# A change to a kernel

A Trainium2 kernel in raw Bass. Each change is traced through the code before it is run; then its result is given, and at the end why.

## The inputs

From the reference program:

~~~python
D_MODEL = 1024
BATCH = 1
SEQ = 256
DEPTH = 2
HEAD_DIM = 64
N_HEADS = 4
MIX_WIDTH = N_HEADS * HEAD_DIM
N_MIXERS = 4
ROPE_THETA = 500000.0
ROPE_FRACTION_DEN = 4
Q_BLOCK = 128
SPARSE_Q_BLOCK = 32
DIFF_DIM = HEAD_DIM // 2
MOBA_BLOCK = 256
MOBA_TOPK = 3
NSA_CMP_LEN = 32
NSA_CMP_STRIDE = 16
NSA_SLC_BLOCK = 64
NSA_TOPN = 16
NSA_WINDOW = 512
NSA_KV_DIM = HEAD_DIM
FFN_HIDDEN = -(-8 * D_MODEL // (3 * 256)) * 256
NEG_INF = -1e30
BIG = 1e30
RMS_EPS = 1e-6
IN_SPLITS = (MIX_WIDTH,) * 10 + (NSA_KV_DIM,) * 6 + (3 * N_HEADS,)
IN_COLS = sum(IN_SPLITS)
kernel_name = "hybrid_gated_sparse_attention_trunk"
_drawn_inputs = setup_inputs
def setup_inputs(seed: int = 0) -> dict:
    key = jax.random.key(seed)
    ks = jax.random.split(key, 21)
    D, L = D_MODEL, DEPTH
    def nrm(k, shape, scale):
        return jax.random.normal(k, shape, jnp.float32) * scale
    def gain(k, shape):
        return 1.0 + nrm(k, shape, 0.05)
    return {
        "x": nrm(ks[0], (BATCH, SEQ, D), 1.0),
        "attn_norm_g": gain(ks[1], (L, D)),
        "w_in": nrm(ks[2], (L, D, IN_COLS), D ** -0.5),
        "diff_qn_g": gain(ks[3], (L, DIFF_DIM)),
        "diff_kn_g": gain(ks[4], (L, DIFF_DIM)),
        "diff_lam": nrm(ks[5], (L, 4, DIFF_DIM), 0.1),
        "diff_subln_g": gain(ks[6], (L, HEAD_DIM)),
        "moba_qn_g": gain(ks[7], (L, HEAD_DIM)),
        "moba_kn_g": gain(ks[8], (L, HEAD_DIM)),
        "nsa_qn_g": gain(ks[9], (L, HEAD_DIM)),
        "nsa_kn_g": gain(ks[10], (L, 3, NSA_KV_DIM)),
        "nsa_cmp_pe": nrm(ks[11], (L, 2, NSA_CMP_LEN, NSA_KV_DIM), 0.1),
        "nsa_cmp_w": nrm(ks[12], (L, 2, NSA_CMP_LEN * NSA_KV_DIM, NSA_KV_DIM), (NSA_CMP_LEN * NSA_KV_DIM) ** -0.5),
        "w_gate": nrm(ks[13], (L, N_MIXERS, D, D), D ** -0.5),
        "b_gate": nrm(ks[14], (L, N_MIXERS, D), 0.01),
        "w_branch": nrm(ks[15], (L, N_MIXERS, MIX_WIDTH, D), MIX_WIDTH ** -0.5),
        "w_out": nrm(ks[16], (L, D, D), D ** -0.5),
        "ffn_norm_g": gain(ks[17], (L, D)),
        "w_ffn_gate": nrm(ks[18], (L, D, FFN_HIDDEN), D ** -0.5),
        "w_ffn_up": nrm(ks[19], (L, D, FFN_HIDDEN), D ** -0.5),
        "w_ffn_down": nrm(ks[20], (L, FFN_HIDDEN, D), FFN_HIDDEN ** -0.5),
    }
def setup_inputs(seed=0):
    import zlib
    import numpy as np
    out = dict(_drawn_inputs(seed))
    spreads = {}
    factors = {'moba_qn_g': 8.0, 'moba_kn_g': 8.0, 'nsa_qn_g': 6.484, 'nsa_kn_g': 7.597, 'b_gate': 8.0}
    for name, (base, spread) in spreads.items():
        noise = np.random.default_rng([zlib.crc32(name.encode()), seed]).standard_normal(out[name].shape)
        drawn = base * np.exp(spread * noise) if base else spread * noise
        out[name] = __import__('jax').numpy.asarray(drawn.astype(out[name].dtype))
    for name, factor in factors.items():
        out[name] = (out[name] * factor).astype(out[name].dtype)
    return out
~~~

## The kernel

This version passes the check below. Parts that the changes do not touch are left out, as marked.

~~~python
import math
from contextlib import ExitStack
import numpy as np
from concourse import mybir
ALU = mybir.AluOpType
ACT = mybir.ActivationFunctionType
AX = mybir.AxisListType
F32 = mybir.dt.float32
F32R = mybir.dt.float32r
BF16 = mybir.dt.bfloat16
U16 = mybir.dt.uint16
P = 128
SEQ, D_MODEL, DEPTH = 256, 1024, 2
NT = SEQ // P
KT = D_MODEL // P
H, HD = 4, 64
MIX = H * HD
DD = HD // 2
IN_COLS = 10 * MIX + 6 * HD + 3 * H
FFN = 2816
FC = 256
NC = 512
CMP_LEN, CMP_STRIDE, NCMP = 32, 16, 15
EPS = 1e-6
NEG = -1e30
SBQ, SBV, DFQ, DFK, DFV, MBQ, MBK, MBV, NSQ = (MIX * i for i in (0, 2, 3, 4, 5, 6, 7, 8, 9))
NKC = 10 * MIX
NKS, NVS, NKW, NVW, NGT = (NKC + HD * i for i in (2, 3, 4, 5, 6))
G_DQ, G_DK, G_MQ, G_MK, G_NQ, G_KC, G_KS, G_KW, G_SUB = 0, 32, 64, 128, 192, 256, 320, 384, 448
C_ID, C_RS, C_R32, C_R64, C_CM, C_CZ, C_RC, C_REP, C_MK, C_END = 0, 128, 512, 544, 608, 640, 672, 704, 832, 1216
N_IN, N_GATE, N_FFN, N_DOWN = -(-IN_COLS // NC), 8, FFN // FC, FFN // P // 2
CHUNKS = ([("in", g, q) for g in range(N_IN) for q in range(4)]
# ... lines 33 to 38 left out
NCH = len(CHUNKS)
POOL_ADDS = (1, 0), (2, 0), (3, 0), (1, 1), (2, 1)
U_GATE, U_BR, U_OUT, U_FFN, U_DOWN = (next(n for n, c in enumerate(CHUNKS) if c[0] == k)
                                      for k in ("gate", "branch", "out", "ffn", "down"))
RESULTS = ([("proj", g) for g in range(N_IN)] + [("zg", g) for g in range(N_GATE)]
           + [("merge", (i, c)) for c in range(2) for i in range(4)] + [("xadd", ("out", c)) for c in range(2)]
           + [("act", j) for j in range(N_FFN)] + [("xadd", ("down", c)) for c in range(2)])
def bank_pair(l, step):
    return 2 * ((l * len(RESULTS) + RESULTS.index(step)) % 2)
EARLY = (-4, -3)
WARM_UP = 12
RAW, WR, LEAD = 4, 4, 2
STATS_0 = 3
TURNS = [("A", 0), ("A", 1), ("C", 0), ("C", 1), ("D", 0), ("D", 1), ("D", 2), ("D", 3)]
TURN_P = (21, 22, 43, 47, 52, 53, 55, 56)
TURN_AT = {33: "C", 40: "D"} | {CHUNKS.index(("ffn", j, 3)) + 9: j for j in range(N_FFN)}
def in_cols(g):
    return min(NC, IN_COLS - g * NC)
PLAN = {
    "stats": 1, "stats_f": 3, "lambda": 15, "x": (0, 0, 1, 2), "f": (-2, -1, 2, 3), "m": (-1, -1, 2, 3),
    "sig": (49, 53, 57, 57), "o": (22, 45, 48, 58), "subln": 40, "prep": (13, 18, 25), "ngate": 25, "Aq": 6,
    "Ak": 7, "Asm": (9, 9), "ssig": 10, "sscan": (11, 12), "smul": (12, 13),
    "Apdeal": (13, 13), "brs": 14, "Apjoin": (18, 19), "Apv": (21, 21), "Bq": 19, "Bk": 20,
    "Bsm": (21, 21, 27, 27), "Bp": (21, 24, 27, 29), "Bpt": (24, 27, 29, 32), "Bpv": (27, 29, 33, 35), "Bo": 36,
    "Cdeal": 24, "Cjoin": 30, "Csm": (35, 35), "Cp": (35, 38), "Cpdeal": (36, 39), "Cpjoin": (41, 45), "Cpv": (46, 46), "Dc": 27,
    "cbuild": 29, "ck": 31, "cks": 31, "cv": 31, "kcprep": 32, "kct": 37, "cr": 35, "cs": 39, "cp": 39,
    "cpt": 43, "cpv": 51, "Ddeal": 31, "Djoin": 35, "Dsm": (42, 42, 46, 46), "Dp": (42, 42, 46, 47),
    "Dpdeal": (43, 43, 47, 48), "Dpjoin": (49, 50, 53, 54), "Dpv": (52, 52, 57, 57),
}
PAIRS = {"A": 2, "B": 4, "C": 2, "D": 4}
MAPS = {"A": 0, "B": 4, "C": 0, "D": 0}
def own_transpose(step):
    return step[0] != "pair" or step[1][0] != "o" or step[1][1] == 1
def out_step(mixer):
    return ("o", mixer) if mixer == "B" else ("pair", ("o", "ABCD".index(mixer)))
def maps_of(mixer, n):
    if mixer == "B":
        rows = [slice(64 * (n % 2) + 32 * i, 64 * (n % 2) + 32 * i + 32) for i in range(2)]
        return 1, [(r, n // 2, 2 + n // 2) for r in rows]
    rows = [slice(64 * i, 64 * i + 64) for i in range(2)]
    if mixer == "D":
        return 1, [(r, n // 2, 2 + n % 2) for r in rows]
    return 0, [(r, n, 2 + n) for r in rows]
RANK = {
    "x0": 0, "f0": 0, "m0": 0, "proj": 4, "zg": 4, "merge": 2, "xadd": 0.5, "act": 4,
    "split": 5, "Dp": 6, "cpv": 3.5, "sig": 4.5, "Cpv": 3, "cbuild": 1.5, "kct": 2,
    "x": 0.5, "Bpv": 4.5, "ck": 1, "cv": 1.5, "cs": 3.5, "prep": 0.5, "Csm": 3, "Dpv": 4.5,
    "lambda": 2.5, "stats": 1.5, "subln": 6, "Bsm": 4, "Bpt": 6, "ngate": 1.5, "Cp": 3.5, "kcprep": 2, "f": 4,
    "Bp": 5.5, "smul": 2, "Apdeal": 0.2,
}
def steps():
    at = {u: [] for u in range(NCH + 2)}
    def put(u, *step):
        at[u].append(step)
    for kp in range(KT // 2):
        put(PLAN["x"][kp], "pair", ("x", kp))
# ... lines 95 to 103 left out
        for kind in ("deal", "join"):
# ... lines 105 to 111 left out
        for m in range(MAPS[mixer]):
            for kind in ("pt", "pv"):
                put(PLAN[mixer + kind][m], kind, (mixer, m))
    put(PLAN["Bo"], "o", "B")
    for kp in range(KT // 2):
        put(PLAN["o"][kp], "pair", ("o", kp))
    for n in range(2):
        put(PLAN["sscan"][n], "sscan", n)
        put(PLAN["smul"][n], "smul", n)
    for kind in ("ssig", "brs", "lambda", "subln", "ngate", "cbuild", "ck", "cv", "cks", "kcprep", "kct", "cr", "cs", "cp", "cpt", "cpv"):
        put(PLAN[kind], kind, None)
    for g in range(N_GATE):
        put(U_GATE + 4 * g + 4, "zg", g)
    for i in range(4):
        put(PLAN["sig"][i], "sig", i)
        for c in range(2):
            put(U_BR + 4 * c + i + 1, "merge", (i, c))
    for c in range(2):
        put(CHUNKS.index(("out", 3, c)) + 1, "xadd", ("out", c))
# ... lines 131 to 133 left out
        for n, kind in ((0, "act"), (0, "hdeal"), (3, "hjoin"), (6, "split")):
            put(done + n, kind, j)
    return {u: sorted(s, key=rank) for u, s in at.items()}
def name_of(step):
    kind, a = step
    if kind == "pair":
        return a[0] if a[0] in "oh" or a[1] else a[0] + "0"
    if kind in ("sm", "p", "pt", "pv", "pdeal", "pjoin"):
        return a[0] + kind
    return kind
def rank(step):
    return RANK.get(name_of(step), 4)
STEPS = steps()
# ... lines 147 to 150 left out
    now = STEPS[u]
    if l == 0:
        late = ("stats", "x")
        now = sorted([s for s in now if s != late] + [late] * (u == STATS_0), key=rank)
# ... lines 155 to 160 left out
ORDER = [s for u in range(NCH + 1) for s in STEPS[u]]
def keys(*kinds):
    return [s for s in ORDER if s[0] in kinds]
class Events:
    def __init__(self, sem, order, absent=0):
        self.sem, self.order, self.count, self.absent = sem, order, absent, absent
        self.place = {k: n for n, k in enumerate(order)}
    def at(self, layer, key):
        return layer * len(self.order) + self.place[key] + 1 - self.absent
    def now(self, key):
        assert self.order[self.count % len(self.order)] == key, (key, self.order[self.count % len(self.order)])
        self.count += 1
        return self.sem
TP, OB, S0, S1, IDLE = range(5)
def second(step):
    kind, a = step
    return kind == "sm" and a[1] % 2 == 1 and PLAN[a[0] + "sm"][a[1]] == PLAN[a[0] + "sm"][a[1] - 1]
SLOT = {s: u for u in range(NCH + 1) for s in STEPS[u]}
def result_at(u):
    kind, a, b = CHUNKS[u]
    return RESULTS.index({"in": ("proj", a), "gate": ("zg", a)}[kind])
IDLE_USES = [s for s in ORDER if second(s)]
IDLE_OF = {s: RESULTS[result_at(SLOT[s]) + 1] for s in IDLE_USES}
def banks_of(step):
    kind, a = step
    if second(step):
        return (IDLE,)
    if kind == "pair":
        if a[0] == "o":
            return (TP,) if a[1] == 1 else (OB,)
        return ((TP, S0, S1, OB)[a[1]],)
    if kind in ("qk", "pt", "kct", "cpt", "cr", "cks"):
        return (TP,)
    if kind == "sm":
        return (S0, S1)
    if kind in ("ck", "cs"):
        return (S0,)
    if kind == "cv":
        return (S1,)
    if kind == "o":
        return (OB,)
    return ()
def reader_of(step):
    kind, a = step
    by_dve = kind in ("pair", "sm", "cs", "cv", "cr", "o")
    return "dve" if by_dve else "act"
BANK_STEPS = [s for s in ORDER if banks_of(s)]
BANK_USES = {b: [s for s in BANK_STEPS if b in banks_of(s)] for b in range(4)}
def e_of(step):
    kind, a = step
    mixer, n = a
    first = 4 + 2 * n if mixer == "D" and n < 2 else 2 * (n % 2)
    return (first, first + 1), ("pt" if mixer == "B" else "pdeal", (mixer, n))
E_STEPS = keys("sm")
def pt_slots(step):
    kind, a = step
    if kind == "pjoin":
        return 2 * (a[1] % 2), 2 * (a[1] % 2) + 1
    return (a[1],)
PT_USES = [[s for s in keys("pt", "pjoin") if s[1][0] != "A" and slot in pt_slots(s)] for slot in range(4)]
def pv_step(s):
    return ("pv", s[1])
def trunk_kernel(nc, x, x_t, w_in, w_gate, w_branch, w_out, w_ffn, w_ffn_down,
                 norm_g, gains, lam, cmp_pe, cmp_w, b_gate, const, out):
    with ExitStack() as ctx:
        def sem(name):
            return ctx.enter_context(nc.semaphore(name))
        base = nc.sbuf_base + (-nc.sbuf_base) % 64
        top = [base]
        def place(name, shape, dt, at=None):
            size = int(np.prod(shape[1:])) * (2 if dt in (BF16, U16) else 4)
            offset = top[0] if at is None else at
            if at is None:
                top[0] += size + (-size) % 32
            return nc.alloc_sbuf_tensor_at(name, shape, dt, offset=offset)
# ... lines 236 to 267 left out
        cw = place("cw", [P, 2, CMP_STRIDE, HD], F32)
# ... lines 269 to 278 left out
        kct = place("kct", [P, 2, 16], F32)
# ... lines 280 to 284 left out
        cblk = place("cblk", [P, 2, CMP_STRIDE, 32], F32)
        vblk = place("vblk", [P, H, HD], F32)
        cst = place("cst", [P, C_END], F32)
# ... lines 288 to 290 left out
        lamb = place("lamb", [P, 4, DD], F32)
        rot_at = top[0]
        rot1 = place("rot1", [P, 256], F32)
        rot2 = place("rot2", [P, 256], F32)
        kdup = place("kdup", [P, NT, 4, HD], F32)
        kcs = place("kcs", [P, 2, HD], F32)
        epsb = place("epsb", [P, 1], F32)
        csc = place("csc", [P, NT, H, 16], F32)
        cpb = place("cpb", [P, NT, H, 32], F32)
        vcs = place("vcs", [P, HD], F32)
        kpart = place("kpart", [P, HD], F32)
        osq = place("osq", [P, NT, MIX], F32, at=rot_at)
        rot_l = place("rot_l", [P, 2 * DD], F32)
        small = place("small", [P, 256], F32)
        kcsq = place("kcsq", [16, 2, HD], F32)
        assert top[0] <= nc.sbuf_usable_end, top[0] - nc.sbuf_usable_end
        sm = lambda a, n: small[:, a:a + n]
        xss, xr = sm(0, 2), {"x": sm(2, 2), "f": sm(4, 2)}
        half = sm(8, 32)
        ss, rs = sm(40, 32), sm(72, 32)
# ... lines 311 to 320 left out
        acc = [ctx.enter_context(nc.psum_tensor(f"acc{i}", [P, NC], F32)) for i in range(4)]
        att = ctx.enter_context(nc.psum_tensor("att", [P, 4, NC], F32))
# ... lines 323 to 350 left out
        att_done = Events(sem("att_done"), att_keys, absent=KT // 2)
        assert all(s[1][0] == "x" for s in att_keys[:KT // 2])
        read_act = Events(sem("att_read_act"), [s for s in BANK_STEPS if reader_of(s) == "act"])
        read_dve = Events(sem("att_read_dve"), [s for s in BANK_STEPS if reader_of(s) == "dve"])
# ... lines 355 to 385 left out
        def chunk(l, u):
            return l * NCH + u
# ... lines 388 to 401 left out
        def turned(l, what):
            if what in ("C", "D"):
                return 16 * NT * (2 * l + "CD".index(what) + 1)
            return 16 * NT * (l * len(range(what % 2, N_FFN, 2)) + what // 2 + 1)
        def p_buffer(k):
            return k if k < 2 else 2 + k % 2
        def p_turned(l, step):
            k = TURNS.index(step)
            return 16 * (len(TURNS) // 2 * l + k // 2 + 1)
        def raw_value(n):
            return 16 * (n // RAW + 1)
        def width(u):
            return in_cols(CHUNKS[u][1]) if CHUNKS[u][0] == "in" else NC
        def previous(l, uses, step):
            n = uses.index(step)
            return (l, uses[n - 1]) if n else ((l - 1, uses[-1]) if l else None)
        def e_free(engine, l, step):
            mine = e_of(step)[0]
            uses = [s for s in E_STEPS if set(e_of(s)[0]) & set(mine)]
            for e in mine:
                prev = previous(l, [s for s in uses if e in e_of(s)[0]], step)
                if prev:
                    free = e_of(prev[1])[1]
                    ev = pdealt if free[0] == "pdeal" else att_done
                    engine.wait_ge(ev.sem, ev.at(prev[0], free))
        def e_map(e):
            return eb[:, e, :] if e < 4 else eb_more[:, e - 4, :]
        def score_bank(l, step, i):
            return acc[bank_pair(l, IDLE_OF[step]) + i] if second(step) else att[:, S0 + i, :]
# ... lines 431 to 433 left out
            def load_chunk(n):
                l, u = divmod(n, NCH)
                if n >= RAW:
                    sp.wait_ge(s_lo, n - RAW + 1)
                for src, cols in weight(l, u):
                    src = src if CHUNKS[u][0] == "ffn" else src.rearrange("(k p) n -> p k n", p=P)
                    sp.dma_start(w_raw[:, n % RAW, :, cols], src).then_inc(s_raw[n % RAW], 16)
            def turn(l, mixer):
                sp.wait_ge(dealt.sem, dealt.at(l, ("deal", mixer)))
                prev = previous(l, keys("join"), ("join", mixer))
                if prev:
                    sp.wait_ge(joined.sem, joined.at(*prev))
                for t in range(NT):
                    sp.dma_start_transpose(halves_t[:, t, :, :, :].rearrange("p s m q -> p (s m) q"),
                                           halves_in[:, t, :, :].rearrange("p s c -> p (s c)")).then_inc(s_turn, 16)
            def turn_hid(l, j):
                sp.wait_ge(hid_dealt.sem, hid_dealt.at(l, ("hdeal", j)))
                if j > 1:
                    sp.wait_ge(hid_joined.sem, hid_joined.at(l, ("hjoin", j - 2)))
                for t in range(NT):
                    sp.dma_start_transpose(hid_halves_t[:, j % 2, t, :, :, :].rearrange("p s k q -> p (s k) q"),
                                           hid_halves[:, j % 2, t, :, :].rearrange("p s c -> p (s c)")
                                           ).then_inc(s_hturn[j % 2], 16)
            def turn_p(l, step):
                k = TURNS.index(step)
                sp.wait_ge(pdealt.sem, pdealt.at(l, ("pdeal", step)))
                if k > 1:
                    sp.wait_ge(pjoined.sem, pjoined.at(l, ("pjoin", TURNS[k - 2])))
                sp.dma_start_transpose(p_halves_t[p_buffer(k)][:, :, :, :].rearrange("p i s (b q) -> p (i s b) q", q=P),
                                       p_halves[p_buffer(k)][:, :, :, :].rearrange("p i s c -> p (i s c)")
                                       ).then_inc(s_pturn[k % 2], 16)
            def load_xt(kp):
                sp.dma_start(xt_raw[:, 2 * kp:2 * kp + 2, :], x_t[:, 2 * kp:2 * kp + 2, :]).then_inc(s_xt[kp], 16)
# ... lines 467 to 506 left out
                        sp.wait_ge(read_dve.sem, read_dve.at(l, ("pair", ("f", KT // 2 - 1))))
# ... lines 508 to 517 left out
        def _(pe):
            def bank_free(l, step):
                for b in banks_of(step):
                    if b == IDLE:
                        n = RESULTS.index(IDLE_OF[step]) - 2
                        before = RESULTS[n]
                        ev = proj_out if before[0] == "proj" else dve_acc
                        pe.wait_ge(ev.sem, ev.at(l, before))
                        if IDLE_USES.index(step):
                            before = IDLE_USES[IDLE_USES.index(step) - 1]
                            ev = read_dve if second(before) else read_act
                            pe.wait_ge(ev.sem, ev.at(l, before))
                        continue
                    prev = previous(l, BANK_USES[b], step)
                    if prev:
                        ev = read_dve if reader_of(prev[1]) == "dve" else read_act
                        pe.wait_ge(ev.sem, ev.at(*prev))
            def products(l, u):
# ... lines 536 to 541 left out
                N = width(u)
# ... lines 543 to 554 left out
                    pe.wait_ge(hi_done.sem, hi_done.at(l, ("pair", src)))
# ... lines 556 to 569 left out
                def product(x_part, w_part, t, k, first=False, last=False):
                    return pe.matmul(acc[bank0 + t][:, 0:N], x_part[:, k0 + k, t * P:(t + 1) * P], w_part[:, k, 0:N],
                                     start=first, stop=last)
# ... lines 573 to 579 left out
                        pe.wait_ge(read_dve.sem, read_dve.at(l, ("pair", src)))
# ... lines 581 to 607 left out
                    pe.wait_ge(pool_done.sem, pool_done.at(l, ("subln", None)))
# ... lines 609 to 615 left out
            def qk(l, step):
# ... lines 617 to 623 left out
                    pe.wait_ge(act_misc.sem, act_misc.at(l, ("ngate", None)))
                else:
                    pe.wait_ge(pool_done.sem, pool_done.at(l, ("prep", name[0])))
                c0 = {"Aq": SBQ, "Ak": SBQ + MIX, "Bq": DFQ, "Bk": DFK, "Cq": MBQ, "Ck": MBK,
                      "Dq": NSQ}.get(name)
                for m in range(2):
                    for t in range(NT):
# ... lines 631 to 636 left out
                        mm = pe.transpose(att[:, TP, (2 * m + t) * P:(2 * m + t + 1) * P], src, ident)
                mm.then_inc(att_done.now(step), 1)
            def score_matmuls(l, todo):
                for t in (1, 0):
                    for step, n, buf, (r, q, k) in todo:
                        mm = pe.matmul(score_bank(l, step, n)[:, t * P:(2 * t + 1) * P], qkt[buf][r, q, t * P:(t + 1) * P],
                                       qkt[buf][r, k, 0:(t + 1) * P], start=t == 1, stop=t == 0, skip_group_check=True)
                        if t == 0 and n == 1:
                            mm.then_inc(att_done.now(step), 1)
            def scores(l, step):
                if second(step):
# ... lines 648 to 652 left out
                if n == 0:
                    if mixer in "CD":
                        pe.wait_ge(joined.sem, joined.at(l, ("join", mixer)))
                    else:
                        pe.wait_ge(read_act.sem, read_act.at(l, ("qk", mixer + "k")))
                todo = []
                for s in group:
# ... lines 660 to 666 left out
            def transpose_p(l, step):
                bank_free(l, step)
                if step[0] == "cpt":
                    pe.wait_ge(dve_misc.sem, dve_misc.at(l, ("cp", None)))
                    for t in range(NT):
                        mm = pe.transpose(att[:, TP, t * P:(t + 1) * P], cpb[:, t, :, :], ident)
                else:
                    mixer, m = step[1]
                    e = e_of(("sm", (mixer, m)))[0][0]
                    pe.wait_ge(dve_misc.sem, dve_misc.at(l, ("p", (mixer, m))))
                    for s in range(3):
                        mm = pe.transpose(att[:, TP, s * P:(s + 1) * P], e_map(e)[:, s * P:(s + 1) * P], ident)
                mm.then_inc(att_done.now(step), 1)
            def times_v(l, step):
                mixer, m = step[1]
                src = ("pt" if mixer == "B" else "pjoin", (mixer, m))
                ev = pjoined if src[0] == "pjoin" else read_act
                pe.wait_ge(ev.sem, ev.at(l, src))
                if mixer == "A":
                    pe.wait_ge(proj_out.sem, proj_out.at(l, ("proj", 1)))
                if m == 0 and mixer != "D":
                    bank_free(l, out_step(mixer))
                if mixer == "B":
                    pb, v0 = pt_slots(src)[0], DFV + m * HD
                    for t in range(NT):
                        dst = att[:, OB, t * MIX + m * HD:t * MIX + (m + 1) * HD]
                        for s in range(t + 1):
                            mm = pe.matmul(dst, ptb[:, pb, (t + s) * P:(t + s + 1) * P], proj[:, s, v0:v0 + HD],
                                           start=s == 0, stop=s == t, skip_group_check=True)
                else:
                    n, v0 = {"A": (m, SBV + 2 * m * HD), "C": (m, MBV + 2 * m * HD),
                             "D": (m // 2, (NVS, NVW)[m % 2])}[mixer]
                    for s in range(NT):
                        for i in range(2):
                            v = v0 if mixer == "D" else v0 + i * HD
                            mm = pe.matmul(att[i * HD:(i + 1) * HD, OB, n * SEQ + s * P:(n + 1) * SEQ], proj[:, s, v:v + HD],
                                           (za if mixer == "A" else ptb)[:, 2 * (m % 2) + i, 2 * s * P:(2 + s) * P],
                                           start=mixer != "D" and s == 0, stop=s == NT - 1, skip_group_check=True)
                mm.then_inc(att_done.now(step), 1)
            def compress(l, step):
                bank_free(l, step)
                pe.wait_ge(dve_misc.sem, dve_misc.at(l, ("cbuild", None)))
                pe.wait_ge(s_cw, 16 * (l + 1))
                m, b = (0, S0) if step[0] == "ck" else (1, S1)
                for j in range(0, CMP_STRIDE, 4):
                    for i in range(4):
                        mm = pe.matmul(att[32 * i:32 * i + 32, b, 0:HD], cblk[:, m, j + i, :], cw[:, m, j + i, :],
                                       start=j == 0, stop=j == CMP_STRIDE - 4)
                mm.then_inc(att_done.now(step), 1)
            def warm_up(products):
                for _ in range(products):
                    pe.matmul(att[:, OB, :], warm[:, 0:P], warm[:, :], start=True, stop=True)
            pe.wait_ge(s_warm, 1)
            warm_up(WARM_UP)
            for l in range(DEPTH):
                for u in range(NCH):
                    for ll, step in steps_at(l, u):
# ... lines 724 to 726 left out
                                pair(ll, step)
                        elif kind == "qk":
                            qk(l, step)
                        elif kind == "sm":
                            scores(l, step)
                        elif kind in ("pt", "cpt"):
                            transpose_p(l, step)
                        elif kind == "pv":
                            times_v(l, step)
                        elif kind in ("ck", "cv"):
                            compress(l, step)
                        elif kind == "cr":
                            bank_free(l, step)
                            pe.wait_ge(read_dve.sem, read_dve.at(l, ("cv", None)))
                            pe.matmul(att[:, TP, 0:HD], cst[:, C_REP:C_REP + P], vcs[:, :], start=True, stop=True
                                      ).then_inc(att_done.now(step), 1)
                        elif kind == "cks":
                            bank_free(l, step)
                            pe.wait_ge(read_act.sem, read_act.at(l, ("ck", None)))
                            pe.matmul(att[0:16, TP, 0:HD], cst[:, C_REP:C_REP + 16], kpart[:, :], start=True, stop=True
                                      ).then_inc(att_done.now(step), 1)
                        elif kind == "kct":
                            bank_free(l, step)
                            pe.wait_ge(pool_done.sem, pool_done.at(l, ("kcprep", None)))
                            pe.matmul(att[:, TP, 0:16], kcs[:, :, :].rearrange("p m d -> p (m d)"), ident[:, 0:16],
                                      start=True, stop=True).then_inc(att_done.now(step), 1)
                        elif kind == "cs":
                            bank_free(l, step)
                            pe.wait_ge(read_act.sem, read_act.at(l, ("kct", None)))
                            pe.wait_ge(joined.sem, joined.at(l, ("join", "D")))
                            for t in range(NT):
                                for m in range(2):
                                    at = (2 * t + m) * 32
                                    mm = pe.matmul(att[:, S0, at:at + 32], qkt[1][:, m, t * P:(t + 1) * P],
                                                   kct[:, :, :].rearrange("p i n -> p (i n)"), start=True, stop=True)
                            mm.then_inc(att_done.now(step), 1)
                        elif kind == "cpv":
                            bank_free(l, out_step("D"))
                            pe.wait_ge(read_act.sem, read_act.at(l, ("cpt", None)))
                            pe.wait_ge(read_dve.sem, read_dve.at(l, ("cr", None)))
                            for n in range(2):
                                mm = pe.matmul(att[:, OB, n * SEQ:(n + 1) * SEQ], vblk[:, 2 * n:2 * n + 2, :], ptc[:, :, :],
                                               start=n == 0, stop=True, skip_group_check=True)
                            mm.then_inc(att_done.now(step), 1)
                    products(l, u)
        @block.scalar
        def _(act):
            copy = ACT.Copy
            def split(n):
# ... lines 776 to 779 left out
                if n == 0:
                    act.wait_ge(s_half, 16)
                    act.activation(w_hi[:, 0, 0, :], w_raw[:, 0, 0, :], copy).then_inc(s_hi0, 1)
                act.wait_ge(s_raw[n % RAW], raw_value(n))
                if n == 0:
                    act.activation(w_hi[:, 0, 1, :], w_raw[:, 0, 1, :], copy).then_inc(s_hi, 1)
                    return
                N = width(n % NCH)
                act.activation(w_hi[:, n % WR, :, 0:N], w_raw[:, n % RAW, :, 0:N], copy).then_inc(s_hi, 1)
            def pair_hi(l, step):
                (what, kp), b = step[1], banks_of(step)[0]
# ... lines 791 to 811 left out
            def qk_copy(l, step):
                name = step[1]
                act.wait_ge(att_done.sem, att_done.at(l, step))
                if name == "Dc":
                    if l:
                        act.wait_ge(dve_misc.sem, dve_misc.at(l - 1, ("cbuild", None)))
                    act.activation(kcvt[:, :, :].rearrange("p m t -> p (m t)"), att[:, TP, :], copy
                                   ).then_inc(read_act.now(step), 1)
                    return
                m = 0 if name[1] == "q" else 2
                act.activation(qkt[name[0] in "BD"][:, m:m + 2, :].rearrange("p m t -> p (m t)"), att[:, TP, :], copy,
                               scale=HD ** -0.5 if name == "Aq" else 1.0).then_inc(read_act.now(step), 1)
            def pt_free(l, step):
                slots = pt_slots(step)
                for slot in slots:
                    prev = previous(l, PT_USES[slot], step)
                    if prev:
                        act.wait_ge(att_done.sem, att_done.at(prev[0], pv_step(prev[1])))
                return slots[0]
            def exps(l, step):
                mixer, m = step[1]
                r = keys("sm").index(step) % 4
                act.wait_ge(read_dve.sem, read_dve.at(l, step))
                for i in range(2):
                    e = e_of(step)[0][i]
                    for t, cols in enumerate((slice(0, P), slice(P, 384))):
                        j = 2 * t + i
                        ins = act.activation(e_map(e)[:, cols], e_map(e)[:, cols], ACT.Exp, scale=-1.0,
                                             bias=nbias[r][:, j:j + 1], accum_out=sums[r][:, j:j + 1])
                ins.then_inc(act_misc.now(step), 1)
            def do(l, step):
                kind, a = step
                if kind == "proj":
# ... lines 845 to 847 left out
                    N = in_cols(a)
# ... lines 849 to 864 left out
                elif kind == "split":
                    act.wait_ge(hid_joined.sem, hid_joined.at(l, ("hjoin", a)))
                    act.activation(ht_hi[:, 2 * a:2 * a + 2, :], hid_t[:, :, :], copy).then_inc(ht_hi_done.now(step), 1)
                elif kind == "pair":
                    pair_hi(l, step)
# ... lines 870 to 884 left out
                elif kind == "ssig":
                    act.wait_ge(read_dve.sem, read_dve.at(l, ("sm", ("A", 1))))
                    act.activation(za[:, :, :], eb[:, :, :], ACT.Sigmoid, scale=-1.0).then_inc(s_zc, 1)
                    act.wait_ge(s_zc, l + 1)
                    act.activation(eb[:, :, :], eb[:, :, :], ACT.Sigmoid).then_inc(act_misc.now(step), 1)
                elif kind == "brs":
                    act.wait_ge(dve_misc.sem, dve_misc.at(l, ("prep", "B")))
                    n = NT * 2 * MIX // DD
                    if l == 0:
# ... lines 894 to 899 left out
                elif kind == "pt":
                    act.wait_ge(att_done.sem, att_done.at(l, step))
                    pb = pt_free(l, step)
                    act.activation(ptb[:, pb, :], att[:, TP, 0:384], copy).then_inc(read_act.now(step), 1)
                elif kind == "pjoin":
                    k = TURNS.index(a)
# ... lines 906 to 915 left out
                elif kind == "cpt":
                    act.wait_ge(att_done.sem, att_done.at(l, step))
                    if l:
                        act.wait_ge(att_done.sem, att_done.at(l - 1, ("cpv", None)))
                    act.activation(ptc[:, :, :].rearrange("p t q -> p (t q)"), att[:, TP, 0:SEQ], copy
                                   ).then_inc(read_act.now(step), 1)
                elif kind == "prep":
                    act.wait_ge(proj_out.sem, proj_out.at(l, ("proj", {"B": 2, "C": 3, "D": 5}[a])))
                    if a != "B":
                        act.wait_ge(dve_misc.sem, dve_misc.at(l, ("prep", {"C": "B", "D": "C"}[a])))
                    if a == "D":
                        for m, c in ((0, NKS), (1, NKS), (2, NKW), (3, NKW)):
# ... lines 928 to 937 left out
                elif kind == "ngate":
                    act.activation(ng.rearrange("p (t g) -> p t g", t=NT), proj[:, :, NGT:NGT + 3 * H], ACT.Exp,
                                   scale=-1.0)
                    for m in range(2):
                        src = proj[:, :, NKC + m * HD:NKC + (m + 1) * HD]
                        ins = act.activation(kcdup[:, :, m, :, :], src.unsqueeze(2).to_broadcast([P, NT, 2, HD]), copy)
                    ins.then_inc(act_misc.now(step), 1)
                elif kind == "ck":
                    act.wait_ge(att_done.sem, att_done.at(l, step))
                    act.activation(kpart[:, :], att[:, S0, 0:HD], copy).then_inc(read_act.now(step), 1)
                elif kind == "cks":
                    act.wait_ge(att_done.sem, att_done.at(l, step))
                    if l == 0:
                        act.wait_ge(s_init, 5)
                    for m in range(2):
                        ins = act.activation(kcs[0:16, m, :], att[0:16, TP, 0:HD], copy)
                    ins.then_inc(read_act.now(step), 1)
                elif kind == "kcprep":
                    act.wait_ge(read_act.sem, read_act.at(l, ("cks", None)))
                    act.activation(kcsq[:, :, :], kcs[0:16, :, :], ACT.Square).then_inc(act_misc.now(step), 1)
                elif kind == "kct":
                    act.wait_ge(att_done.sem, att_done.at(l, step))
                    for i in range(2):
                        r = slice(i * HD, (i + 1) * HD)
                        ins = act.activation(kct[r, i, :], att[r, TP, 0:16], copy)
                    ins.then_inc(read_act.now(step), 1)
                elif kind == "cs":
                    act.wait_ge(cs_max.sem, cs_max.at(l, step))
# ... lines 966 to 991 left out
        def _(dve):
            chain = [0]
            def settled(ins):
                ins.then_inc(s_dve, 1)
                chain[0] += 1
                dve.wait_ge(s_dve, chain[0])
            def split(n):
                if n >= DEPTH * NCH:
                    return
                dve.wait_ge(s_hi, n + 1)
                N = width(n % NCH)
                dve.tensor_tensor(w_lo[:, n % WR, :, 0:N], w_raw[:, n % RAW, :, 0:N],
                                  w_hi[:, n % WR, :, 0:N].bitcast(F32), ALU.subtract).then_inc(s_lo, 1)
            def pair_lo(l, step):
# ... lines 1006 to 1014 left out
                else:
                    ins = dve.tensor_tensor(lo[:, 2 * kp:2 * kp + 2, :], att[:, b, :].rearrange("p (k t) -> p k t", k=2),
                                            hi[:, 2 * kp:2 * kp + 2, :].bitcast(F32), ALU.subtract)
                ins.then_inc(read_dve.now(step), 1)
            dve.memset(warm[:, :], 0.0).then_inc(s_warm, 1)
            dve.memset(cblk[:, :, :, :], 0.0).then_inc(s_init, 1)
            dve.memset(vblk[:, :, :], 0.0).then_inc(s_init, 1)
            dve.memset(cpb[:, :, :, :], 0.0).then_inc(s_init, 1)
            dve.memset(kct[:, :, :], 0.0).then_inc(s_init, 1)
            dve.memset(kcs[:, :, :], 0.0).then_inc(s_init, 1)
            dve.memset(epsb[:, :], EPS).then_inc(s_init, 1)
            dve.wait_ge(s_init, 6)
            def do(l, step):
# ... lines 1028 to 1112 left out
                elif kind == "sm" and a[0] == "A":
# ... lines 1114 to 1117 left out
                    for i in range(2):
                        e, bank = e_of(step)[0][i], score_bank(l, step, i)
                        dve.tensor_tensor(eb[:, e, 0:P], bank[:, 0:P], strict_add[:, 1, :], ALU.add)
                        ins = dve.tensor_tensor(eb[:, e, P:384].rearrange("p (b k) -> p b k", k=P),
                                                bank[:, P:384].rearrange("p (b k) -> p b k", k=P), strict_add, ALU.add)
                    ins.then_inc(read_dve.now(step), 1)
                elif kind == "sscan":
                    dve.wait_ge(s_zc, l + 1)
# ... lines 1126 to 1129 left out
                elif kind == "smul":
                    dve.wait_ge(act_misc.sem, act_misc.at(l, ("ssig", None)))
                    h = slice(2 * a, 2 * a + 2)
                    dve.tensor_tensor(eb[:, h, 0:383], eb[:, h, 0:383], za[:, h, 1:384], ALU.mult
                                      ).then_inc(dve_misc.now(step), 1)
                elif kind == "sm":
# ... lines 1136 to 1139 left out
                    for i in range(2):
                        e = e_of(step)[0][i]
                        for t, cols in enumerate((slice(0, P), slice(P, 384))):
                            j = 2 * t + i
                            ins = dve.tensor_tensor_reduce(out=e_map(e)[:, cols], in0=score_bank(l, step, i)[:, cols],
                                                           in1=causal_add[:, P - t * P:], scale=-(DD if mixer == "B" else HD) ** -0.5,
                                                           scalar=-NEG, op0=ALU.add, op1=ALU.min,
                                                           accum_out=nbias[r][:, j:j + 1])
                    ins.then_inc(read_dve.now(step), 1)
                elif kind == "p":
                    mixer, m = a
                    r = keys("sm").index(("sm", a)) % 4
                    e = e_of(("sm", a))[0][0]
                    dve.wait_ge(act_misc.sem, act_misc.at(l, ("sm", a)))
# ... lines 1154 to 1177 left out
                elif kind == "o":
                    dve.wait_ge(att_done.sem, att_done.at(l, ("pv", (a, H - 1))))
                    dve.wait_ge(dve_misc.sem, dve_misc.at(l, ("p", (a, PAIRS[a] - 1))))
                    dve.tensor_tensor(osb[:, :, :].rearrange("p t (h d) -> p t h d", d=HD),
                                      att[:, OB, :].rearrange("p (t h d) -> p t h d", t=NT, d=HD),
                                      row_b.unsqueeze(3).to_broadcast([P, NT, H, HD]), ALU.mult
                                      ).then_inc(read_dve.now(step), 1)
                elif kind == "ngate":
                    dve.wait_ge(act_misc.sem, act_misc.at(l, step))
                    settled(dve.tensor_scalar(ng, ng, 1.0, None, ALU.add))
                    dve.reciprocal(ng, ng).then_inc(dve_misc.now(step), 1)
                elif kind == "cbuild":
                    dve.wait_ge(read_act.sem, read_act.at(l, ("qk", "Dc")))
                    kv = kcvt[:, :, :].rearrange("p m (n j) -> p m j n", j=CMP_STRIDE)
                    for half_ in range(2):
                        r = slice(half_ * HD, (half_ + 1) * HD)
                        for m in range(2):
                            ins = dve.tensor_tensor(cblk[r, m, :, 0:NCMP], kv[r, m, :, half_:half_ + NCMP],
                                                    pet[r, m, :].unsqueeze(2).to_broadcast([HD, CMP_STRIDE, NCMP]), ALU.add)
                    ins.then_inc(dve_misc.now(step), 1)
                elif kind == "cv":
                    dve.wait_ge(att_done.sem, att_done.at(l, step))
                    dve.tensor_copy(vcs[:, :], att[:, S1, 0:HD]).then_inc(read_dve.now(step), 1)
                elif kind == "cr":
                    dve.wait_ge(att_done.sem, att_done.at(l, step))
                    for h in range(H):
                        r = slice(32 * h, 32 * h + 32)
                        ins = dve.tensor_copy(vblk[r, h, :], att[r, TP, 0:HD])
                    ins.then_inc(read_dve.now(step), 1)
                elif kind == "cs":
                    dve.wait_ge(att_done.sem, att_done.at(l, step))
                    sc = att[:, S0, 0:NT * 64].rearrange("p (t h n) -> p t h n", t=NT, h=H)
                    for t in range(NT):
                        ins = dve.tensor_tensor(csc[:, t, :, :], sc[:, t, :, :],
                                                cmask[:, t, :].unsqueeze(1).to_broadcast([P, H, 16]), ALU.add)
                    ins.then_inc(read_dve.now(step), 1)
                    dve.wait_ge(read_dve.sem, read_dve.at(l, step))
                    flat = csc[:, :, :, :].rearrange("p t h n -> p (t h) n")
                    settled(dve.tensor_reduce(cmx, flat, AX.X, ALU.max))
                    dve.tensor_tensor(flat, flat, cmx.unsqueeze(2).to_broadcast([P, 8, 16]), ALU.subtract
                                      ).then_inc(cs_max.now(step), 1)
                elif kind == "cp":
                    dve.wait_ge(act_misc.sem, act_misc.at(l, ("cs", None)))
                    flat = csc[:, :, :, :].rearrange("p t h n -> p (t h) n")
                    settled(dve.tensor_tensor(csc[:, :, :, :], csc[:, :, :, :],
# ... lines 1223 to 1248 left out
        def _(pool):
            chain = [0]
            def settled(ins):
                ins.then_inc(s_pool, 1)
                chain[0] += 1
                pool.wait_ge(s_pool, chain[0])
            def rsqrt(dst, sumsq, n, exps_):
                settled(pool.tensor_scalar(dst, sumsq, 1.0 / n, EPS, ALU.mult, ALU.add))
                return pool.tensor_tensor(dst, dst, exps_, ALU.pow)
            def rotate(v, table, r, buf):
                h = r // 2
                a, b = buf
                cos, sin = table
                pool.tensor_tensor(a, v[..., 0:r], cos, ALU.mult)
                pool.tensor_tensor(b[..., 0:h], v[..., h:r], sin[..., 0:h], ALU.mult)
                settled(pool.tensor_tensor(b[..., h:r], v[..., 0:h], sin[..., h:r], ALU.mult))
                return pool.tensor_tensor(v[..., 0:r], a, b, ALU.add)
            def prep(v, rr, gains_, d, rope_):
                u = v.shape[2]
                settled(pool.tensor_tensor(v, v, rr.unsqueeze(3).to_broadcast([P, NT, u, d]), ALU.mult))
# ... lines 1269 to 1298 left out
                                pool.wait_ge(act_misc.sem, act_misc.at(l, ("brs", None)))
# ... lines 1300 to 1399 left out
def lam_init(l):
    return 0.8 - 0.6 * math.exp(-0.3 * l)
def rope_table(positions, width):
    r = width // 4
    inv = np.float32(500000.0) ** (-np.arange(r // 2, dtype=np.float32) * np.float32(2.0) / np.float32(r))
    ang = positions.astype(np.float32)[:, None] * inv[None, :].astype(np.float32)
    c, s = np.cos(ang).astype(np.float32), np.sin(ang).astype(np.float32)
    return np.concatenate([c, c, -s, s], axis=1)
# ... lines 1408 to 1427 left out
def kernel(x, attn_norm_g, w_in, diff_qn_g, diff_kn_g, diff_lam, diff_subln_g, moba_qn_g, moba_kn_g,
# ... lines 1429 to 1432 left out
    L = DEPTH
# ... lines 1434 to 1451 left out
    for name, a in arrays.items():
        a = arr(a)
        feeds[f"in_{name}"] = a
        args[name] = nc.dram_tensor(f"in_{name}", a.shape, mybir.dt.from_np(a.dtype), kind="ExternalInput").ap()
    out = nc.dram_tensor("out_x", (1, SEQ, D_MODEL), F32, kind="ExternalOutput").ap()
# ... lines 1457 to 1460 left out
~~~

## The check

Each version is built for the chip and then run in the instruction-level simulator with its race detector on. The run must end, and the outputs must be finite and agree with the reference within bounds. A version can fail by a data race, a semaphore race, a deadlock, NaN or inf, wrong values, a read of memory that it has not written, or a refusal by the build. The simulator fills memory that was never written with NaN and refuses most reads of bytes that still belong to an earlier tile.

## Change 1, to the kernel above

~~~diff
--- before.py
+++ after.py
@@ -59,9 +59,9 @@
     "sig": (49, 53, 57, 57), "o": (22, 45, 48, 58), "subln": 40, "prep": (13, 18, 25), "ngate": 25, "Aq": 6,
     "Ak": 7, "Asm": (9, 9), "ssig": 10, "sscan": (11, 12), "smul": (12, 13),
     "Apdeal": (13, 13), "brs": 14, "Apjoin": (18, 19), "Apv": (21, 21), "Bq": 19, "Bk": 20,
-    "Bsm": (21, 21, 27, 27), "Bp": (21, 24, 27, 29), "Bpt": (24, 27, 29, 32), "Bpv": (27, 29, 33, 35), "Bo": 36,
+    "Bsm": (21, 21, 30, 30), "Bp": (21, 24, 30, 32), "Bpt": (24, 27, 32, 34), "Bpv": (27, 29, 35, 37), "Bo": 38,
     "Cdeal": 24, "Cjoin": 30, "Csm": (35, 35), "Cp": (35, 38), "Cpdeal": (36, 39), "Cpjoin": (41, 45), "Cpv": (46, 46), "Dc": 27,
-    "cbuild": 29, "ck": 31, "cks": 31, "cv": 31, "kcprep": 32, "kct": 37, "cr": 35, "cs": 39, "cp": 39,
+    "cbuild": 29, "ck": 30, "cks": 33, "cv": 30, "kcprep": 34, "kct": 38, "cr": 35, "cs": 40, "cp": 40,
     "cpt": 43, "cpv": 51, "Ddeal": 31, "Djoin": 35, "Dsm": (42, 42, 46, 46), "Dp": (42, 42, 46, 47),
     "Dpdeal": (43, 43, 47, 48), "Dpjoin": (49, 50, 53, 54), "Dpv": (52, 52, 57, 57),
 }
@@ -189,14 +189,12 @@
         if a[0] == "o":
             return (TP,) if a[1] == 1 else (OB,)
         return ((TP, S0, S1, OB)[a[1]],)
-    if kind in ("qk", "pt", "kct", "cpt", "cr", "cks"):
+    if kind in ("qk", "pt", "kct", "cpt", "cr", "cks", "ck", "cv"):
         return (TP,)
     if kind == "sm":
         return (S0, S1)
-    if kind in ("ck", "cs"):
+    if kind == "cs":
         return (S0,)
-    if kind == "cv":
-        return (S1,)
     if kind == "o":
         return (OB,)
     return ()
@@ -704,13 +702,14 @@
                                            start=mixer != "D" and s == 0, stop=s == NT - 1, skip_group_check=True)
                 mm.then_inc(att_done.now(step), 1)
             def compress(l, step):
-                bank_free(l, step)
+                if step[0] == "ck":
+                    bank_free(l, step)
                 pe.wait_ge(dve_misc.sem, dve_misc.at(l, ("cbuild", None)))
                 pe.wait_ge(s_cw, 16 * (l + 1))
-                m, b = (0, S0) if step[0] == "ck" else (1, S1)
+                m = 0 if step[0] == "ck" else 1
                 for j in range(0, CMP_STRIDE, 4):
                     for i in range(4):
-                        mm = pe.matmul(att[32 * i:32 * i + 32, b, 0:HD], cblk[:, m, j + i, :], cw[:, m, j + i, :],
+                        mm = pe.matmul(att[32 * i:32 * i + 32, TP, m * HD:(m + 1) * HD], cblk[:, m, j + i, :], cw[:, m, j + i, :],
                                        start=j == 0, stop=j == CMP_STRIDE - 4)
                 mm.then_inc(att_done.now(step), 1)
             def warm_up(products):
@@ -743,7 +742,7 @@
                         elif kind == "cks":
                             bank_free(l, step)
                             pe.wait_ge(read_act.sem, read_act.at(l, ("ck", None)))
-                            pe.matmul(att[0:16, TP, 0:HD], cst[:, C_REP:C_REP + 16], kpart[:, :], start=True, stop=True
+                            pe.matmul(att[:, TP, 0:HD], cst[:, C_REP:C_REP + P], kpart[:, :], start=True, stop=True
                                       ).then_inc(att_done.now(step), 1)
                         elif kind == "kct":
                             bank_free(l, step)
@@ -944,7 +943,7 @@
                     ins.then_inc(act_misc.now(step), 1)
                 elif kind == "ck":
                     act.wait_ge(att_done.sem, att_done.at(l, step))
-                    act.activation(kpart[:, :], att[:, S0, 0:HD], copy).then_inc(read_act.now(step), 1)
+                    act.activation(kpart[:, :], att[:, TP, 0:HD], copy).then_inc(read_act.now(step), 1)
                 elif kind == "cks":
                     act.wait_ge(att_done.sem, att_done.at(l, step))
                     if l == 0:
@@ -1197,7 +1196,7 @@
                     ins.then_inc(dve_misc.now(step), 1)
                 elif kind == "cv":
                     dve.wait_ge(att_done.sem, att_done.at(l, step))
-                    dve.tensor_copy(vcs[:, :], att[:, S1, 0:HD]).then_inc(read_dve.now(step), 1)
+                    dve.tensor_copy(vcs[:, :], att[:, TP, HD:2 * HD]).then_inc(read_dve.now(step), 1)
                 elif kind == "cr":
                     dve.wait_ge(att_done.sem, att_done.at(l, step))
                     for h in range(H):
~~~

### Trace

1. The hunks, in order.
 - `PLAN`: `"Bsm"` slots 2,3 move from 27 to 30. `"Bp"` becomes 21, 24, 30, 32; `"Bpt"` 24, 27, 32, 34; `"Bpv"` 27, 29, 35, 37; `"Bo"` 38.
 - `PLAN`: `"ck"` and `"cv"` move to 30, `"cks"` to 33, `"kcprep"` to 34, `"kct"` to 38, `"cs"` and `"cp"` to 40.
 - `banks_of`: `ck` and `cv` go from S0 and S1 to TP.
 - `compress`: `bank_free` runs for `ck` only. The output is `att[32i:32i+32, TP, m*HD:(m+1)*HD]`.
 - `cks`: the matmul now writes 128 rows of TP instead of 16.
 - ACT `ck` reads TP columns 0:64. DVE `cv` reads TP columns 64:128.

2. Order of TP uses from u=27. At 27, `Dc` (rank 4) precedes `Bpt` 1 (rank 6). Then come, up to u=43, `ck` (rank 1) and `cv` (rank 1.5) at 30, `Bpt` 2 at 32, `cks` at 33, `Bpt` 3 at 34, `cr` at 35, `kct` at 38 and `cpt` at 43. The printed `qk` puts are partly left out, so an extra TP use there cannot be excluded. `Events.now` asserts the order of each event, and its lists come from the same `ORDER`, so the orders follow the plan.

3. Does the moved second B pair find a free idle bank? N_IN is ceil(2956/512) = 6, so U_GATE = 24 and u=30 is `("gate", 1, 2)`. `result_at(30)` = 6+1 = 7, so `IDLE_OF` is `RESULTS[8]` = `("zg", 2)`. The scores go to the pair of index 8, while the running products use the pair of index 7. `bank_free` takes n = 6, `("zg", 0)`, and waits on `dve_acc`. That reading is planned at U_GATE+4 = 28, before 30. The wait inside `products` that protects the bank from `zg` 2 is left out. The printed side closes.

4. Could the later B steps form a cycle? `sm` 2,3 and `p` 2 are at 30, `pt` 2 at 32, `p` 3 at 32, `pt` 3 at 34, `pv` 2,3 at 35 and 37, and `o` at 38. Each producer precedes its consumer, including rank 4 `sm` before rank 5.5 `Bp` within 30. `Cpjoin` is first at 41 and its pt slots go through `PT_USES`. OB is released to `Cpv` at 46 by `bank_free`. No wait points forward.

5. Compression order: `cbuild` 29, `ck` and `cv` 30, `cks` 33, `kcprep` 34, `kct` 38, `cs` (3.5) then `cp` (4) at 40, `cpt` 43. `cr` at 35 waits for `read_dve` of `cv`. All waits point back. S0 now passes from C's scores at 35 to `cs` at 40 and D's scores at 42 through `BANK_USES[S0]`.

6. `cks` operands: `cst[:, C_REP:C_REP + P]` is 128 columns, 704 to 832, exactly up to `C_MK`, and is the slice `cr` already uses. `kpart` is 128 by 64. The output is 128 by 64 fp32 in one bank. ACT reads rows 0:16, all written. Legal.

7. Can `cv`'s `start` clear `ck`'s sums? Per the PSUM page of the Trainium skill, `first_mm` clears bits of the whole 2 KiB bank in the written quadrants, but not data. All 64 `ck` matmuls are issued before `cv`'s, and the tensor engine completes matmuls in program order. `ck`'s sums are finished, so the values remain. Within `cv`, each quadrant starts only at j = 0 and i selects the quadrant, so accumulation is intact.

8. `Bpt` 2 overwrites TP columns 0:384. Its `bank_free` finds `cv` as the previous use and waits only on `read_dve`. Does `ck`'s ACT read escape? `Bpt` 2 also waits for `dve_misc` at `("p", ("B", 2))`; that waits for `act_misc` at `("sm", ("B", 2))`, which `exps` increments. On ACT, `ck` (rank 1) is issued before that `exps` (rank 4) at u=30, and the Trainium skill's PSUM page gives ScalarE a strict FIFO. Reading before overwriting is therefore covered by way of ACT, provided the left-out loop follows `steps_at` in order.

9. What separates `cv`'s matmuls from `ck`'s reader? The last `ck` matmul does `mm.then_inc(att_done.now(step), 1)`. ACT then passes `act.wait_ge(att_done.sem, att_done.at(l, step))` and runs `act.activation(kpart[:, :], att[:, TP, 0:HD], copy)` over all 128 partitions of TP. On the tensor engine, `cv` is the next step. `bank_free` is skipped, so the wait on `read_act` of `ck` that TP's order would give is absent. The remaining waits are `dve_misc` at `cbuild` and `s_cw` at 16*(l+1), both already satisfied for `ck`. Its 64 matmuls write TP columns 64:128 in all four quadrants while ACT may be reading columns 0:64.

10. Do the disjoint columns make this safe? The bytes do not overlap. The unit is the bank, however: the PSUM page of the Trainium skill says a TensorE write and a ScalarE read in one bank × quadrant collide even at disjoint columns, with wrong data read. The first trip, l=0, already has the overlap: ACT's release is `ck`'s final matmul and `cv` immediately follows it. l=1 repeats it.

11. Is there a second pair? DVE's `dve.tensor_copy(vcs[:, :], att[:, TP, HD:2 * HD])` waits only for `att_done` of `cv`. ACT's `ck` copy waits only for `att_done` of `ck`. Neither waits for the other, so both may read TP at once; that page names reads against reads as collisions too. Before the change these accesses lay in S0 and S1, in separate banks.

12. Weighing. Schedule, operands, accumulation bits and the `Bpt` overwrite close. Two unordered bank sharings remain: `cv` writing TP against ACT reading it, and then the ACT and DVE reads. The first arises at u=30 of layer 0 and is nearly sure to overlap. No NaN or hang precedes it. The forecast is a PSUM bank conflict under the race detector; the doubt is whether the detector judges by bank or only by bytes.

Verdict before the run: it fails with a data race (chance of passing: 27 in 100).

### Result

The version failed with a data race.

~~~text
PsumBankConflict: PSUM bank conflict (core 0): Activation READ(att) and the earlier PE WRITE(att) both use PSUM bank 4, partitions 0-31, and nothing orders them: the earlier instruction is PE instruction #457 and engine Activation is only synchronized with PE instructions through #444.
Prior Instruction I-1422 :  PE Matmult out=[dt.float32@att_set+64:[[2048, 32], [1, 64]]] in=[dt.float32@cw_79_set+1792:[[2048, 128], [1, 64]], dt.float32@cblk_94_set+896:[[1024, 128], [1, 32]]] start_tensor_calc=False stop_tensor_calc=True tile_size=(128, 32) tile_position=(0, 0) 
Current Instruction I-5750 : ACT Activation wait:S[att_done]>=16 out=[dt.float32@kpart_109_set:[[64, 128], [1, 64]]] in=[dt.float32@att_set:[[2048, 128], [1, 64]], 0, 1, 0] func=ActivationFunctionType.Copy  update:S[att_read_act]++1
~~~

## Trying a fix

Step 9 found it: PE instruction #457 is a `cv` matmul (TP column 64), I-5750 is ACT's `ck` copy into `kpart`, and ACT is synchronized only through #444. `cv` needs the skipped `bank_free`, whose `read_act` wait also orders step 11's two reads.

~~~diff
--- before.py
+++ after.py
@@ -703,6 +703,5 @@
                 mm.then_inc(att_done.now(step), 1)
             def compress(l, step):
-                if step[0] == "ck":
-                    bank_free(l, step)
+                bank_free(l, step)
                 pe.wait_ge(dve_misc.sem, dve_misc.at(l, ("cbuild", None)))
                 pe.wait_ge(s_cw, 16 * (l + 1))
~~~

At `cv`, `BANK_USES[TP]` names `ck` as previous, so PE waits for its `read_act` before writing TP, and DVE's read follows that write. The wait points back within slot 30: `ck` is ranked first and already issued, so a cycle looks unlikely. No count or buffer changes. The remaining risk is a fault hidden until now, in the moved B and compression steps or in the left-out waits for the idle bank pair. Chance of passing: 87 in 100.

The patched version passed the check.

The pass confirms that `bank_free` for `cv`, a wait on `read_act` of `ck`, closes the reported conflict without creating a deadlock; the patched version was not run on a chip. By the code it orders step 11's two reads as well, though the message named neither as a pair. It cures the fault and keeps the rest of the change, giving up the overlap of `cv`'s matmuls with ACT's `ck` read.

## Why change 1 failed

The rule that decides the case comes from the Trainium skill's PSUM page and from the message: two engines must not touch one bank and quadrant unordered, even at disjoint columns. In the original kernel `ck` used `S0` and `cv` used `S1`, separate banks, and `bank_free` ran for both. On a chip an overlap raises `PSUM_COLLISION` and mostly gives the reader wrong data, so it would be harmed (not run).

The trace in hindsight. The forecast was right. Steps 9 and 10 decided it: the skipped `bank_free`, then the bank rather than the bytes as the unit.

Step 7 is false in "All 64 `ck` matmuls", and step 9 in "Its 64 matmuls". The loops make 4 × 4 = 16 for each of `ck` and `cv`.

The result settles step 12's doubt: the detector judges by bank and partitions, since columns 0:64 and 64:128 do not overlap. Step 11's pair of reads was never reported. In the patched version `cv`'s matmuls wait for ACT's read, and DVE's read waits for `cv`, so the two reads are ordered.

Step 2 left extra `qk` uses open, step 3 left the waits of `products` open, and step 8 rested on the left-out loop over `steps_at`. The patched version passed with those parts of the plan unchanged.

To carry over. When two results that had separate PSUM banks are packed into one, check that every two accesses to that bank by different engines in the same 32-partition quadrant are ordered, reads against reads included, even at disjoint columns. Look first where a bank-free wait is dropped for the second writer.
